# A change to a kernel

A Trainium2 kernel in raw Bass. Each change is traced through the code before it is run; then its result is given, and at the end why.

## The inputs

From the reference program:

~~~python
D_MODEL = 1024
BATCH = 1
SEQ = 512
DEPTH = 1
CHUNK = 64
QUERY_BLOCK = 2 * CHUNK
SB_HEADS = 8
SB_HEAD_DIM = 64
SB_WIDTH = SB_HEADS * SB_HEAD_DIM
CONV_GROUPS = 8
CONV_WIDTH = D_MODEL // 2
CONV_K = 3
N_BRANCHES = 2
IN_WIDTH = 3 * SB_WIDTH + 3 * CONV_WIDTH + N_BRANCHES * D_MODEL
PEER_HEADS = 8
PEER_QUERY_DIM = 256
PEER_HALF = PEER_QUERY_DIM // 2
N_KEYS = 128
N_EXPERTS = N_KEYS * N_KEYS
PEER_TOPK = 16
PEER_TOKEN_BLOCK = 128
RMS_EPS = 1e-6
kernel_name = 'hybrid_stickbreak_shortconv_peer'
_drawn_inputs = setup_inputs
def setup_inputs(seed: int = 0) -> dict:
    key = jax.random.key(seed)
    ks = jax.random.split(key, 16)
    f32 = jnp.float32
    nrm = lambda k, shape, s: jax.random.normal(k, shape, f32) * s
    return {
        'x': nrm(ks[0], (BATCH, SEQ, D_MODEL), 1.0),
        'norm_mix': 1.0 + nrm(ks[1], (DEPTH, D_MODEL), 0.02),
        'w_in': nrm(ks[2], (DEPTH, D_MODEL, IN_WIDTH), D_MODEL ** -0.5),
        'conv_w': nrm(ks[3], (DEPTH, CONV_K, 1, CONV_WIDTH), CONV_K ** -0.5),
        'conv_b': nrm(ks[4], (DEPTH, CONV_WIDTH), 0.01),
        'w_branch_a': nrm(ks[5], (DEPTH, SB_WIDTH, D_MODEL), SB_WIDTH ** -0.5),
        'w_branch_b': nrm(ks[6], (DEPTH, CONV_WIDTH, D_MODEL), CONV_WIDTH ** -0.5),
        'w_out': nrm(ks[7], (DEPTH, D_MODEL, D_MODEL), D_MODEL ** -0.5),
        'norm_ffn': 1.0 + nrm(ks[8], (DEPTH, D_MODEL), 0.02),
        'w_q': nrm(ks[9], (DEPTH, D_MODEL, PEER_HEADS * PEER_QUERY_DIM), D_MODEL ** -0.5),
        'sub_keys': nrm(ks[10], (DEPTH, PEER_HEADS, 2, N_KEYS, PEER_HALF), PEER_HALF ** -0.5),
        'expert_u': nrm(ks[11], (DEPTH, N_EXPERTS, D_MODEL), D_MODEL ** -0.5),
        'expert_v': nrm(ks[12], (DEPTH, N_EXPERTS, D_MODEL), PEER_HEADS ** -0.5),
        'final_norm': 1.0 + nrm(ks[13], (D_MODEL,), 0.02),
    }
def setup_inputs(seed=0):
    import zlib
    import numpy as np
    out = dict(_drawn_inputs(seed))
    spreads = {}
    factors = {'conv_b': 4.98, 'final_norm': 7.535, 'norm_ffn': 2.675}
    for name, (base, spread) in spreads.items():
        noise = np.random.default_rng([zlib.crc32(name.encode()), seed]).standard_normal(out[name].shape)
        drawn = base * np.exp(spread * noise) if base else spread * noise
        out[name] = __import__('jax').numpy.asarray(drawn.astype(out[name].dtype))
    for name, factor in factors.items():
        out[name] = (out[name] * factor).astype(out[name].dtype)
    return out
~~~

## The kernel

This version passes the check below. Parts that the changes do not touch are left out, as marked.

~~~python
from contextlib import ExitStack
import numpy as np
import concourse.bass as bass
from concourse import mybir
F = mybir.dt.float32
R = mybir.dt.float32r
U32 = mybir.dt.uint32
ALU = mybir.AluOpType
ACT = mybir.ActivationFunctionType
X = mybir.AxisListType.X
ds = bass.ds
P = 128
T = 512
D = 1024
NB = T // P
C = D // P
SBW = 512
CW = 512
HEADS = 8
PAIRS = HEADS // 2
HD = 64
CT = CW // P
KEYS = 128
LISTS = 16
TOPK = 16
# ... lines 26 to 29 left out
PRIMED = 1
# ... lines 31 to 33 left out
GB0 = GA0 + D
ROW = {0: 0, 1: 512, 3: 896, 2: 1024}
ZW = 1280
DB = NB - 1
DT = DB * P
# ... lines 39 to 51 stand in the diff
    ath = m.put("ath", 52, [P, PAIRS, T], R)
    atl = m.put("atl", 60, [P, PAIRS, T], R)
    cvh = m.put("cvh", 68, [P, CT, T], R)
    cvl = m.put("cvl", 76, [P, CT, T], R)
    mgh = m.put("mgh", 84, [P, C, T], R)
    mgl = m.put("mgl", 100, [P, C, T], R)
    xn = m.put("xn", 84, [P, NB, D])
    raw = [m.put(f"raw{i}", 116 + 4 * i, [P, C, P]) for i in range(3)]
    wh = [m.put(f"wh{i}", 128 + 4 * i, [P, C, P], R) for i in range(3)]
    wl = [m.put(f"wl{i}", 140 + 4 * i, [P, C, P], R) for i in range(3)]
# ... lines 62 to 75 left out
    ot = [m.put(f"ot{i}", 193 + 2 * i, [P, T]) for i in range(2)]
    keyT = m.put("keyT", 152, [P, LISTS, KEYS])
    key = m.put("key", 160, [P, LISTS, P])
# ... lines 79 to 84 stand in the diff
    ss = st[:, 0:2, :]
    var, rs, tmp = (st[:, i, :] for i in range(2, 5))
    pj = psum[0:3]
    zt = psum[3:6]
    av = psum[6]
    tp = psum[7]
    S = {n: sem(n) for n in (
# ... lines 92 to 97 left out
    w_hi = [sem(f"w_hi{i}") for i in range(3)]
    w_lo = [sem(f"w_lo{i}") for i in range(3)]
# ... lines 100 to 109 left out
    with nc.Block() as block:
        @block.sync
        def _(sp_):
            for free in (*w_lo, *(S[n] for n in ("t_used", "av_lo", "x_added", "s_out", "oT_full", "s_full"))):
                sp_.sem_inc(free, PRIMED)
            for b in range(NB):
                sp_.dma_start(acc[:, b, :], a["x"][0, b * P:(b + 1) * P, :]).then_inc(x_in[b], 16)
            for r0, n, src in ((0, C, a["norm_mix"][0].rearrange("(c p) -> c p", p=P)),
# ... lines 118 to 120 left out
                sp_.dma_start(rows[r0:r0 + n, :], src).then_inc(S["rows_in"], 16)
            sp_.dma_start(gain[:], a["norm_ffn"].broadcast_to([P, D])).then_inc(S["gain_in"], 16)
            def load(slot, r, src):
                sp_.wait_ge(S["rows_in"], 64)
# ... lines 125 to 148 stand in the diff
        @block.gpsimd
        def _(pool):
# ... lines 151 to 157 stand in the diff
                    (tri, ones, ALU.is_ge, 0.0, -1, 1),
                    (causal, ones, ALU.is_gt, 0.0, 1, -1),
                    (gap, zeros, ALU.is_gt, FAR, 1, -1)):
                last = nc.gpsimd.affine_select(out=out_[:], in_=in_[:], compare_op=op, fill=fill, base=0,
                                               pattern=[[step, P]], channel_multiplier=per)
            last.then_inc(S["consts"], 1)
            pool.wait_ge(S["consts"], 1)
            nc.gpsimd.tensor_copy(tri_r[:], tri[:])
            nc.gpsimd.tensor_copy(ones_r[:], ones[:]).then_inc(S["sum_consts"], 1)
            def split(slot, r):
                pool.wait_ge(w_hi[slot], r + 1)
                nc.gpsimd.tensor_tensor(wl[slot][:], raw[slot][:], wh[slot][:].bitcast(F),
                                        ALU.subtract).then_inc(w_lo[slot], 1)
# ... lines 171 to 180 left out
        def _(pe):
# ... lines 182 to 194 left out
            def norm_project(first, n0, r):
                ring = len(nb_ring)
# ... lines 197 to 326 left out
            def score_list(slot, i):
                pe.wait_ge(taken[slot], i + (L4 + C // 2 + 1))
                pe.wait_ge(S["s_out"], i * 2 + PRIMED)
                at = slice(i * 2 + slot, i * 2 + slot + 1) if isinstance(i, int) else ds(i * 2 + slot, 1)
# ... lines 331 to 345 left out
        def _(act):
            def squares(half, columns):
                for b in range(NB):
                    nc.scalar.activation(squared[:, b, columns], acc[:, b, columns], ACT.Square,
                                         accum_out=ss[:, half, b:b + 1]).then_inc(S["sq_done"], 1)
# ... lines 351 to 392 left out
            for b in range(NB):
                act.wait_ge(x_in[b], 16)
                nc.scalar.activation(squared[:, b, :], acc[:, b, :], ACT.Square,
                                     accum_out=ss[:, 0, b:b + 1]).then_inc(S["sq_done"], 1)
# ... lines 397 to 401 left out
            def conv_hi(t):
                at = slice(t, t + 1) if isinstance(t, int) else ds(t, 1)
# ... lines 404 to 433 left out
            def gated(r, c, before=None):
# ... lines 435 to 449 left out
                at = slice(c, c + 1) if isinstance(c, int) else ds(c, 1)
# ... lines 451 to 491 left out
        def _(dve):
# ... lines 493 to 532 left out
            def wide(mask):
# ... lines 534 to 560 left out
            def attention_lo(p):
                dve.wait_ge(S["av_hi"], p + 1)
                at = slice(p, p + 1) if isinstance(p, int) else ds(p, 1)
# ... lines 564 to 566 left out
            def convolve(t):
                def step(n, ins):
                    ins.then_inc(S["conv"], 1)
                    dve.wait_ge(S["conv"], t * 3 + n)
                cols = vecs[:, 16:32].rearrange("p (k t) -> p k t", k=4)
                at = slice(t, t + 1) if isinstance(t, int) else ds(t, 1)
# ... lines 573 to 631 left out
def rank_stage(nc, sem, m, score):
# ... lines 633 to 640 left out
    EACH = 33
    best8, rest8 = slice(0, 8), slice(8, 16)
    flat_c, flat_l = (t[:].rearrange("p u x y -> p u (x y)") for t in (cand, cleft))
    def rank(dve, g, k):
        if g < HEADS:
            of = [(SPARSE, g, 0), (0, g, 1)]
            both_best, both_picks = best[:, :, g, :], picks[:, :, g, :, :]
        else:
            b, h = 1 + (g - HEADS) // PAIRS, 2 * ((g - HEADS) % PAIRS)
            of = [(b, h, b - 1), (b, h + 1, b - 1)]
            both_best, both_picks = best[:, b - 1, h:h + 2, :], picks[:, b - 1, h:h + 2, :, :]
        v, n0 = nc.vector, EACH * g
        parts = [(i, q, score[:, b, 2 * h + q, :], picks[:, s, h, 2 + q, :]) for i, (b, h, s) in enumerate(of) for q in range(2)]
# ... lines 654 to 690 left out
        elif k == 10:
            dve.wait_ge(ranked, n0 + 29)
            for i in range(2):
                v.max_index(pos[:, i, rest8], bests[i][:, rest8], flat_l[:, i, :]).then_inc(ranked, 1)
        elif k == 11:
            dve.wait_ge(ranked, n0 + 31)
            v.tensor_single_scalar(both_picks[:, :, 0, :], pos[:], 4, ALU.logical_shift_right).then_inc(ranked, 1)
            v.tensor_single_scalar(both_picks[:, :, 1, :], pos[:], TOPK - 1, ALU.bitwise_and).then_inc(ranked, 1)
# ... lines 699 to 765 stand in the diff
    hv = hd.rearrange("i (r s) t -> i r s t", s=2)
# ... lines 767 to 781 stand in the diff
                    sp_.wait_ge(ut_full[s], r + PRIMED)
                    sp_.dma_start(raw[s][:].unsqueeze(1), uv[:, ds(r, 1), s, :]).then_inc(u_in[s], 16)
            def load_rows(s, at):
                sp_.dma_start(v_raw[s][:].rearrange("p j d -> p (j d)").unsqueeze(1), vv[:, at, :]).then_inc(v_in[s], 16)
# ... lines 786 to 808 stand in the diff
            for s in range(2):
                sp_.wait_ge(h_out[s], (HALF + PRIMED) * 16)
            with sp_.Fori(1, ROUNDS) as r:
                for s in range(2):
                    sp_.wait_ge(w_lo[s], r + PRIMED)
                    load_acts(s, ds(r * 2 + s, 1))
                    load_gates(s, ds(r * 2 + s, 1))
                    sp_.wait_ge(v_lo[s], r + PRIMED)
                    load_rows(s, ds(r * 2 + s, 1))
            for n, b in enumerate((SPARSE, *range(DB))):
                sp_.wait_ge(Z["normed"], n + 1)
                sp_.dma_start(out[0, b * P:(b + 1) * P, :], acc[:, b, :]).then_inc(Z["out"], 16)
            sp_.wait_ge(Z["out"], NB * 16)
        @block.tensor
# ... lines 823 to 831 stand in the diff
                pe.wait_ge(h_done[s], r + PRIMED)
                for c in range(C):
                    for n, (w, x) in enumerate(((uh, xh), (uh, xl), (ul, xh))):
                        last = nc.tensor.matmul(zb[s][:, 0:DT], w[s][:, c, :], x[:, c, 0:DT],
                                                start=(c == 0 and n == 0), stop=(c == C - 1 and n == 2))
                last.then_inc(u_mm[s], 1)
            def step(s, r, ahead=True):
# ... lines 839 to 877 stand in the diff
            step(1, HALF - 1, ahead=False)
            def down(s, r, first=False, final=False):
                pe.wait_ge(v_lo[s], r + 1 + PRIMED)
# ... lines 881 to 886 stand in the diff
                                                    v[s][:, j, half * T:(half + 1) * T],
                                                    start=(first and j == 0 and n == 0),
                                                    stop=(final and j == G4 - 1 and n == 2))
                    if final:
# ... lines 891 to 899 stand in the diff
                for s in range(2):
                    down(s, r)
            down(0, ROUNDS - 1)
            down(1, ROUNDS - 1, final=True)
        @block.scalar
        def _(act):
            def high(n):
# ... lines 907 to 913 stand in the diff
                act.wait_ge(h_out[s], r * 16 + PRIMED * 16)
                nc.scalar.activation(hb[s][:], zb[s][:, 0:DT], ACT.Gelu).then_inc(h_done[s], 1)
                act.wait_ge(h_done[s], r + 1 + PRIMED)
                act.dma_start(hv[:, r:r + 1, s, :], hb[s][:].unsqueeze(1)).then_inc(h_out[s], 16)
            def floats(b):
                act.wait_ge(ranked, EACH * {SPARSE: 8, 1: 12, 2: 16}[b])
                at = slice(0, 2) if b == SPARSE else slice(b - 1, b)
                nc.scalar.activation(pick_f[:, at], picks[:, at, :, 2:4, :], ACT.Copy).then_inc(S["picks_f"], 1)
            def exps(*blocks):
                nc.scalar.preload_act_table_set("exp_and_others")
                for b in blocks:
                    gates = sel[:, ORDER[b] % 2, 2, :]
# ... lines 926 to 948 stand in the diff
            def weights_hi(s, r):
                act.wait_ge(w_f[s], r + 1)
                nc.scalar.activation(wh[s][:], dh[s][:], ACT.Copy).then_inc(w_hi[s], 1)
            high(0)
            for n in range(STEPS):
                if n + 1 < STEPS:
                    high(n + 1)
# ... lines 956 to 983 stand in the diff
                    act.wait_ge(mm_done[s], r)
# ... lines 985 to 991 stand in the diff
            act.wait_ge(S["row_used"], 2 * SLOTS)
            norm(0, SPARSE)
            for b in range(DB):
                act.wait_ge(Z["added"], 2 * b + 2)
                norm(b + 1, b)
        @block.gpsimd
# ... lines 998 to 1009 stand in the diff
                pool.wait_ge(S["eq_hot"], ORDER[b] * 4 + p + 1)
# ... lines 1011 to 1028 stand in the diff
                if n == 6:
                    pool.wait_ge(S["index_ready"], 1)
                    for x in range(RING):
                        fetch(x)
# ... lines 1033 to 1053 stand in the diff
                of = picks[:, 0 if b == SPARSE or b == 1 else 1, half, q, :].unsqueeze(3)
                if p == 0:
                    dve.wait_ge(ranked, EACH * {SPARSE: 8, 0: 8, 1: 12, 2: 16}[b])
                if ORDER[b] * 4 + p >= 2:
                    dve.wait_ge(S["found"], ORDER[b] * 4 + p - 1)
                nc.vector.tensor_tensor(
                    eq[p % 2][:].rearrange("p (h k) x -> p h k x", h=HEADS // 2), of.broadcast_to([P, HEADS // 2, TOPK, TOPK]),
                    iota[:, 0:TOPK].unsqueeze(1).unsqueeze(1).broadcast_to([P, HEADS // 2, TOPK, TOPK]),
                    ALU.is_equal).then_inc(S["eq_hot"], 1)
            def found(b, p):
                half, q = slice(p // 2 * 64, p // 2 * 64 + 64), p % 2
                dve.wait_ge(S["eq_key"], ORDER[b] * 4 + p + 1)
                nc.vector.tensor_reduce(sel[:, ORDER[b] % 2, q, half], eq[p % 2][:], X, ALU.add).then_inc(S["found"], 1)
            def address():
# ... lines 1068 to 1118 stand in the diff
                else:
                    if x > SLOTS:
                        dve.wait_ge(S["row_used"], x)
                    nc.vector.scalar_tensor_tensor(acc3, at, weight[:, k:k + 1], acc3, ALU.mult, ALU.add).then_inc(S["row_used"], 1)
# ... lines 1123 to 1133 stand in the diff
                    for k in range(4 * n, 4 * n + 4):
                        rank(dve, HEADS - 1, k)
                elif n == 3:
                    nc.vector.scalar_tensor_tensor(x3, acc3, st[:, 3, SPARSE:SPARSE + 1], gain[:].rearrange("p (c f) -> p c f", c=C),
                                                   ALU.mult, ALU.mult).then_inc(S["x3_ready"], 1)
# ... lines 1139 to 1146 left out
                elif n == 5:
                    found(SPARSE, 2)
                    found(SPARSE, 3)
                    dve.wait_ge(S["x3_ready"], 1)
                    address()
                elif n == 7:
                    places(0, 0)
                    places(0, 1)
                    gate_out(SPARSE)
                elif n == 8:
                    for p in range(2):
                        found(0, p)
                        places(0, p + 2)
# ... lines 1160 to 1168 stand in the diff
                    elif t == 25:
                        gate_in(b)
                        places(b, 0)
                        places(b, 1)
                    elif t == 27:
                        for p in range(2):
                            found(b, p)
                            places(b, p + 2)
# ... lines 1177 to 1197 stand in the diff
                    nc.vector.tensor_tensor(weight[:], dots[:], gate3[:], ALU.mult).then_inc(S["weighed"], 1)
                    dve.wait_ge(S["weighed"], 2)
                for x in range(rows_done(127 + z - 1), rows_done(127 + z)):
# ... lines 1201 to 1230 left out
def layer(nc, a, out):
    ctx = ExitStack()
    with ctx:
        def sem(name):
            return ctx.enter_context(nc.semaphore(name))
        psum = ctx.enter_context(nc.psum_tensor("psum", [P, 8 * T], F))
        banks = [psum[:, i * T:(i + 1) * T] for i in range(8)]
        m = Map(nc, (nc.sbuf_base + 63) // 64 * 64)
        acc = m.put("acc", 0, [P, NB, D])
        sT = m.put("xTh", 16, [P, C, T], R), m.put("xTl", 32, [P, C, T], R)
        const = {n: m.put(n, 48 + i / 2, [P, P])
                 for i, n in enumerate(("ident", "iota", "tri", "ones", "causal", "gap"))}
        const["vecs"] = m.put("vecs", 51, [P, 32])
        score = m.put("score", 52, [P, NB, LISTS, KEYS])
# ... lines 1245 to 1257 stand in the diff
    import concourse.bacc as _bacc
    from concourse.bass_utils import run_bass_kernel_spmd as _run
    nc = _bacc.Bacc("TRN2", target_bir_lowering=False, num_devices=1)
# ... lines 1261 to 1269 left out
~~~

## The check

Each version is built for the chip and then run in the instruction-level simulator with its race detector on. The run must end, and the outputs must be finite and agree with the reference within bounds. A version can fail by a data race, a semaphore race, a deadlock, NaN or inf, wrong values, a read of memory that it has not written, or a refusal by the build. The simulator fills memory that was never written with NaN and refuses most reads of bytes that still belong to an earlier tile.

## Change 1, to the kernel above

~~~diff
--- before.py
+++ after.py
@@ -39,13 +39,14 @@
 SPARSE = NB - 1
 SLOTS = HEADS * TOPK
 STEPS = KEYS
-RING = 5
+RING, RING_D = 6, 7
+FILLS = 24
 class Map:
     def __init__(self, nc, base):
         self.nc, self.base = nc, base
     def put(self, name, kb, shape, dt=F):
         return self.nc.alloc_sbuf_tensor_at(name, shape, dt, offset=self.base + int(kb * KB))
-def mix_program(nc, sem, psum, m, a, acc, sT, const, u_raw, u_in, u_view, score, rank, gain, st):
+def mix_program(nc, sem, psum, m, a, acc, sT, const, u_raw, u_in, u_view, score, rank, gain, st, tcol, gd, zeroed):
     ident, iota, tri, ones, causal, gap, vecs = (const[k] for k in (
         "ident", "iota", "tri", "ones", "causal", "gap", "vecs"))
     xh, xl = sT
@@ -79,6 +80,7 @@
     rows = m.put("rows", 197, [32, P])
     zeros = m.put("zeros", 199, [P, P])
     count = m.put("count", 199.5, [P, P], U32)
+    token = m.put("token", 201, [P, DB], U32)
     squared = m.put("squared", 162, [P, NB, D])
     tri_r = m.put("tri_r", 200, [P, P], R)
     ones_r = m.put("ones_r", 200.5, [P, P], R)
@@ -125,24 +127,34 @@
                 sp_.wait_ge(w_lo[slot], r + PRIMED)
                 n = src.shape[1]
                 sp_.dma_start(raw[slot][:, 0:n, :], src).then_inc(raw_in[slot], 16)
+            cells = gd.rearrange("i j t -> i (j t)")
+            wide = KEYS * DT // FILLS
+            def fill(n):
+                sp_.dma_start(cells[:, ds(n * wide, wide)].rearrange("p (a x) -> p a x", x=P),
+                              zeros[:].unsqueeze(1).broadcast_to([P, wide // P, P])).then_inc(zeroed, 16)
+            sp_.wait_ge(S["consts"], 1)
             with sp_.Fori(0, PAIRS) as p:
                 for slot, f0 in enumerate((Q0, K0, V0)):
                     load(slot, p * 2, w_in[:, :, ds(p * P + f0, P)])
                 for slot, f0 in enumerate((CB0, CC0, CU0)):
                     load(slot, p * 2 + 1, w_in[:, :, ds(p * P + f0, P)])
+                fill(p)
             with sp_.Fori(0, C) as c:
                 load(0, c + 8, w_in[:, :, ds(c * P + GA0, P)])
                 load(1, c + 8, w_in[:, :, ds(c * P + GB0, P)])
                 load(2, c + 8, w_a[:, :, ds(c * P, P)])
                 sp_.dma_start(raw[2][:, 4:8, :], w_b[:, :, ds(c * P, P)]).then_inc(S["raw_b"], 16)
+                fill(c + PAIRS)
             sp_.wait_ge(S["av_hi"], PAIRS)
             sp_.dma_start(key[:], a["sub_keys"][0].rearrange("h q k c -> k (h q) c")).then_inc(S["key_in"], 16)
             with sp_.Fori(0, C // 2) as i:
                 for slot in range(2):
                     load(slot, i + L4, w_o[:, :, ds(i * 2 * P + slot * P, P)])
+                fill(i + (PAIRS + C))
             with sp_.Fori(0, LISTS // 2) as i:
                 for slot in range(2):
                     load(slot, i + (L4 + C // 2), w_q[:, :, ds(i * 2 * P + slot * P, P)])
+                fill(i + (PAIRS + C + C // 2))
             sp_.wait_ge(S["x_added"], C + PRIMED)
             for i in range(2):
                 sp_.dma_start(u_raw[i][:].unsqueeze(1), u_view[:, i:i + 1, :]).then_inc(u_in[i], 16)
@@ -151,7 +163,9 @@
             nc.gpsimd.memset(ones[:], 1.0)
             nc.gpsimd.memset(zeros[:], 0.0)
             nc.gpsimd.iota(count[:], pattern=[[1, P]], base=0, channel_multiplier=0).then_inc(S["made"], 1)
-            pool.wait_ge(S["made"], 1)
+            nc.gpsimd.iota(token[:], pattern=[[P, DB]], base=0, channel_multiplier=1).then_inc(S["made"], 1)
+            pool.wait_ge(S["made"], 2)
+            nc.gpsimd.tensor_copy(tcol[:], token[:])
             nc.gpsimd.tensor_copy(iota[:], count[:])
             for out_, in_, op, fill, step, per in (
                     (ident, zeros, ALU.not_equal, 1.0, -1, 1),
@@ -699,67 +713,65 @@
     return rank, ranked, EACH, best, picks
 G4 = 4
 ROUNDS = KEYS // G4 // 2
-FIRST, EVERY = 12, 34
-EACH_BLOCK = P // 8
-BATCHES = DT // 8
-def hot_step(k):
-    return FIRST + EVERY * (k // EACH_BLOCK) + 2 * (k % EACH_BLOCK) + 2
-HOT = {hot_step(k): k for k in range(BATCHES)}
-EVAC = {hot_step(k) + 1: k for k in range(BATCHES)}
-GATHER = {hot_step(k) + 3: k for k in range(BATCHES)}
-SEND = {hot_step(4 * q + 3) + 4: q for q in range(BATCHES // 4)}
+RANKED_FROM = {1: 12, 2: 46}
+def puts_done(n):
+    return min(DB * SLOTS, max(0, (n - 9) * 18 // 5))
 def rows_done(n):
     if n < 0:
         return 0
     if n < 128:
-        return min(max(0, n - 7), 4) + min(max(0, (n - 10) // 2), 32) + min(max(0, (n - 75) * 7 // 4), 56) + max(0, (n - 107) * 9 // 5)
+        return max(0, (n - 7) * 16 // 15)
     return rows_done(127) + (n - 127) * (2 * SLOTS - rows_done(127)) // (2 * ROUNDS)
-def experts_program(nc, sem, psum, m, a, acc, sT, const, score, rank_of, gain, st, hd, gd, raw, u_in, u_view, out):
+def ring_plan():
+    plan, users = [], {}
+    for x in range(2 * SLOTS):
+        k = x % RING if x < SLOTS else (x - SLOTS) % RING_D
+        before = users.setdefault(k, [])
+        plan.append((k, before[-1] + 1 if before else 0, len(before) + 1))
+        before.append(x)
+    return plan
+PLAN = ring_plan()
+def experts_program(nc, sem, psum, m, a, acc, sT, const, score, rank_of, gain, st, tcol, zeroed, hd, gd, raw, u_in, u_view, out):
     rank, ranked, EACH, best, picks = rank_of
     ident, iota = const["ident"], const["iota"]
     xh, xl = sT
     uh = [m.put(f"uh{i}", 84 + 4 * i, [P, C, P], R) for i in range(2)]
     ul = [m.put(f"ul{i}", 92 + 4 * i, [P, C, P], R) for i in range(2)]
     hb = [m.put(f"hb{i}", 108 + 1.5 * i, [P, DT]) for i in range(2)]
-    grid = m.put("grid", 112, [P, KEYS, 32])
-    parts = [m.put(f"parts{i}", 128 + 8 * i, [P, 8, 2, KEYS]) for i in range(2)]
-    hot = [m.put(f"hot{i}", 144 + 12 * i, [P, 8, 3, KEYS], R) for i in range(2)]
     sel = m.put("sel", 52, [P, 2, 3, HEADS * TOPK])
     total = m.put("total", 55, [P, 2, HEADS])
     pick_f = m.put("pick_f", 56, [P, 2, HEADS, 2, TOPK])
     eq = [m.put(f"eq{i}", 76 + 4 * i, [P, HEADS * TOPK // 2, TOPK]) for i in range(2)]
-    selT = m.put("selT", 180, [P, 2, DT])
-    gate_hi = m.put("gate_hi", 183, [P, DT], R)
-    gate_lo = m.put("gate_lo", 184.5, [P, DT])
+    place = m.put("place", 58, [P, HEADS * TOPK])
+    row_at = m.put("row_at", 184, [P, DB, SLOTS], U32)
+    gates = m.put("gates", 185.5, [P, DB, SLOTS])
     x3 = m.put("x3", 16, [P, C, T])[:, :, DT:T]
     acc3 = acc[:, SPARSE, :].rearrange("p (c f) -> p c f", c=C)
     index = m.put("index", 111, [P, SLOTS], U32)
     weight = m.put("weight", 111.5, [P, SLOTS])
-    dots = m.put("dots", 186, [P, SLOTS])
-    gate3 = m.put("gate3", 186.5, [P, SLOTS])
-    ring = [m.put(f"ring{i}", 187.75 + 4 * i, [P, D]) for i in range(RING)]
+    dots = m.put("dots", 187, [P, SLOTS])
+    gate3 = m.put("gate3", 51.5, [P, SLOTS])
+    ring = [m.put(f"ring{i}", kb, [P, D]) for i, kb in enumerate((187.75, 191.75, 195.75, 199.75, 203.75, 180, 104))]
     v_raw = [m.put(f"v_raw{i}", 52 + 16 * i, [P, G4, D]) for i in range(2)]
     vh = [m.put(f"vh{i}", kb, [P, G4, D], R) for i, kb in enumerate((112, 84))]
     vl = [m.put(f"vl{i}", kb, [P, G4, D], R) for i, kb in enumerate((128, 16))]
     dh = [m.put(f"dh{i}", kb, [P, G4, DT]) for i, kb in enumerate((144, 168))]
-    dg = [m.put(f"dg{i}", kb, [P, DT // 32, G4, 32]) for i, kb in enumerate((150, 174))]
+    dg = [m.put(f"dg{i}", kb, [P, G4, DT]) for i, kb in enumerate((150, 174))]
     wh = [m.put(f"dwh{i}", kb, [P, G4, DT], R) for i, kb in enumerate((156, 32))]
     wl = [m.put(f"dwl{i}", kb, [P, G4, DT], R) for i, kb in enumerate((162, 38))]
     fnorm = m.put("fnorm", 100, [P, D])
-    junk = m.put("junk", 180, [P, D])
     fst = m.put("fst", 44, [P, 4, NB])
     ss, var, rs, tmp = (fst[:, i, :] for i in range(4))
-    utp = psum[:, 0:2 * T]
+    utp = psum[:, 0:2 * T], psum[:, 6 * T:8 * T]
     zb = [psum[:, (4 + i) * T:(5 + i) * T] for i in range(2)]
-    gp = [psum[:, i * T:(i + 1) * T] for i in (6, 7, 2, 3)]
     sums = [psum[:, i * T:(i + 1) * T] for i in range(2 * DB)]
-    ut_full, ut_hi, ut_lo, u_mm, h_done, h_out, hot_ready, hot_key, g_full = (
-        [sem(f"{n}{i}") for i in range(2)] for n in (
-            "ut_full", "ut_hi", "ut_lo", "u_mm", "h_done", "h_out", "hot_ready", "hot_key", "g_full"))
+    ut_full, ut_hi, ut_lo, u_mm, h_done, h_out = (
+        [sem(f"{n}{i}") for i in range(2)] for n in ("ut_full", "ut_hi", "ut_lo", "u_mm", "h_done", "h_out"))
     S = {n: sem(n) for n in (
-        "picks_f eq_hot eq_key found index_ready exp_in exp_out gate_norm sel_ready selT_full selT_in gate_split hot_eq "
-        "g_evac g_sum g_out x3_ready row_used dot_act weighed").split()}
-    row_in = [sem(f"row_in{i}") for i in range(RING)]
+        "picks_f eq_hot eq_key found index_ready exp_in exp_out gate_norm placed rows_ready gates_ready "
+        "x3_ready row_used dot_act weighed").split()}
+    put_in = [sem(f"put_in{b}") for b in range(DB)]
+    row_in = [sem(f"row_in{i}") for i in range(RING_D)]
     v_in, dg_in, dh_in, v_hi, v_lo, w_f, w_hi, w_lo, mm_done = (
         [sem(f"d_{n}{i}") for i in range(2)] for n in ("v_in", "g_in", "h_in", "v_hi", "v_lo", "w_f", "w_hi", "w_lo", "mm_done"))
     Z = {n: sem("d_" + n) for n in "fn_in sum_full sq root vchain normed out var added".split()}
@@ -767,15 +779,16 @@
     uv = u_view.rearrange("i (r s) d -> i r s d", s=2)
     vv = a["expert_v"][0].rearrange("(i r j) d -> i r (j d)", r=KEYS // G4, j=G4)
     hg = hd.rearrange("i (r j) t -> i r (j t)", j=G4)
-    gv = gd.rearrange("b i (r x) -> i b r x", x=G4 * 32)
+    gv = gd.rearrange("i (r j) t -> i r (j t)", j=G4)
+    cells = gd.rearrange("i j (t o) -> (i j t) o", o=1)
     HALF = STEPS // 2
     ORDER = {SPARSE: 0, 0: 1, 1: 2, 2: 3}
     with nc.Block() as block:
         @block.sync
         def _(sp_):
-            for free in (*ut_full, *u_mm, *h_done, *g_full, S["g_evac"], S["g_sum"], *v_lo, *w_lo):
+            for free in (*ut_full, *u_mm, *h_done, *v_lo, *w_lo):
                 sp_.sem_inc(free, PRIMED)
-            for free in (*h_out, S["g_out"]):
+            for free in h_out:
                 sp_.sem_inc(free, PRIMED * 16)
             def load(r):
                 for s in range(2):
@@ -786,23 +799,25 @@
             def load_acts(s, at):
                 sp_.dma_start(dh[s][:].rearrange("p j t -> p (j t)").unsqueeze(1), hg[:, at, :]).then_inc(dh_in[s], 16)
             def load_gates(s, at):
-                sp_.dma_start(dg[s][:].rearrange("p b j n -> p b (j n)"),
-                              gv[:, :, at, :].rearrange("p b o x -> p b (o x)")).then_inc(dg_in[s], 16)
-            with sp_.Fori(1, HALF - 8) as r:
+                sp_.dma_start(dg[s][:].rearrange("p j t -> p (j t)").unsqueeze(1), gv[:, at, :]).then_inc(dg_in[s], 16)
+            with sp_.Fori(1, HALF - 18) as r:
                 load(r)
-            sp_.wait_ge(S["selT_full"], DB)
+            sp_.wait_ge(S["rows_ready"], DB)
+            sp_.wait_ge(S["gates_ready"], DB)
             load_rows(0, slice(0, 1))
-            with sp_.Fori(HALF - 8, HALF - 6) as r:
+            with sp_.Fori(HALF - 18, HALF - 14) as r:
                 load(r)
             load_rows(1, slice(1, 2))
-            with sp_.Fori(HALF - 6, HALF - 3) as r:
+            with sp_.Fori(HALF - 14, HALF - 2) as r:
                 load(r)
-            sp_.wait_ge(S["g_out"], (DT // 32 + PRIMED) * 16)
             for s in range(2):
                 load_acts(s, slice(s, s + 1))
+            with sp_.Fori(HALF - 2, HALF) as r:
+                load(r)
+            for b in range(DB):
+                sp_.wait_ge(put_in[b], 16 * SLOTS)
+            for s in range(2):
                 load_gates(s, slice(s, s + 1))
-            with sp_.Fori(HALF - 3, HALF) as r:
-                load(r)
             for s in range(2):
                 sp_.wait_ge(ut_full[s], HALF + PRIMED)
             sp_.dma_start(fnorm[:], a["final_norm"].unsqueeze(0).broadcast_to([P, D])).then_inc(Z["fn_in"], 16)
@@ -823,9 +838,9 @@
         def _(pe):
             def transposes(s, r):
                 pe.wait_ge(u_in[s], r * 16 + 16)
-                pe.wait_ge(ut_lo[1 - s], r + s)
+                pe.wait_ge(ut_lo[s], r)
                 for c in range(C):
-                    last = nc.tensor.transpose(utp[:, c * P:(c + 1) * P], raw[s][:, c * P:(c + 1) * P], ident[:])
+                    last = nc.tensor.transpose(utp[s][:, c * P:(c + 1) * P], raw[s][:, c * P:(c + 1) * P], ident[:])
                 last.then_inc(ut_full[s], 1)
             def products(s, r):
                 pe.wait_ge(ut_lo[s], r + 1)
@@ -839,39 +854,12 @@
                 if ahead:
                     transposes(1 - s, r + s)
                 products(s, r)
-            def turn(b):
-                pe.wait_ge(S["sel_ready"], b + 1)
-                pe.wait_ge(S["g_evac"], b * (P // 8) + PRIMED)
-                for n, bank in enumerate((gp[0][:, 0:P], gp[0][:, P:2 * P], gp[1][:, 0:P])):
-                    last = nc.tensor.transpose(bank, sel[:, ORDER[b] % 2, n, :], ident[:])
-                last.then_inc(S["selT_full"], 1)
-            def spread(s, r, k):
-                pe.wait_ge(hot_ready[s], r + 1)
-                pe.wait_ge(hot_key[s], r + 1)
-                pe.wait_ge(S["g_evac"], k + PRIMED)
-                for n in range(8):
-                    last = nc.tensor.matmul(gp[n // 2][:, n % 2 * 2 * P:(n % 2 + 1) * 2 * P], hot[s][:, n, 0, :],
-                                            hot[s][:, n, 1:3, :].rearrange("p g k -> p (g k)"), start=True, stop=True)
-                last.then_inc(g_full[s], 1)
             for c in range(C):
                 if c == 0:
                     pe.wait_ge(u_in[0], 16)
-                last = nc.tensor.transpose(utp[:, c * P:(c + 1) * P], raw[0][:, c * P:(c + 1) * P], ident[:])
+                last = nc.tensor.transpose(utp[0][:, c * P:(c + 1) * P], raw[0][:, c * P:(c + 1) * P], ident[:])
             last.then_inc(ut_full[0], 1)
-            with pe.Fori(0, FIRST // 2) as r:
-                for s in range(2):
-                    step(s, r)
-            for b in range(DB):
-                r0 = (FIRST + EVERY * b) // 2
-                step(0, r0)
-                turn(b)
-                step(1, r0)
-                with pe.Fori(b * 4, b * 4 + 4) as q:
-                    for j in range(4):
-                        for s in range(2):
-                            step(s, q * 4 + (FIRST // 2 + b + 1 + j))
-                        spread(j % 2, q * 2 + j // 2, q * 4 + j)
-            with pe.Fori((FIRST + EVERY * DB) // 2, HALF - 1) as r:
+            with pe.Fori(0, HALF - 1) as r:
                 for s in range(2):
                     step(s, r)
             step(0, HALF - 1)
@@ -881,6 +869,8 @@
                 pe.wait_ge(w_lo[s], r + 1 + PRIMED)
                 for k in range(2 * DB):
                     b, half = k // 2, k % 2
+                    if first and k >= 4:
+                        pe.wait_ge(h_done[k - 4], HALF + PRIMED)
                     for j in range(G4):
                         for n, (w, v) in enumerate(((wh, vh), (wh, vl), (wl, vh))):
                             last = nc.tensor.matmul(sums[k], w[s][:, j, b * P:(b + 1) * P],
@@ -891,9 +881,6 @@
                         last.then_inc(Z["sum_full"], 1)
                 if not final:
                     last.then_inc(mm_done[s], 1)
-            pe.wait_ge(S["g_evac"], BATCHES + PRIMED)
-            for s in range(2):
-                pe.wait_ge(h_done[s], HALF + PRIMED)
             down(0, 0, first=True)
             down(1, 0)
             with pe.Fori(1, ROUNDS - 1) as r:
@@ -907,7 +894,7 @@
                 s, r = n % 2, n // 2
                 act.wait_ge(ut_full[s], r + 1 + PRIMED)
                 act.wait_ge(u_mm[s], r + PRIMED)
-                nc.scalar.activation(uh[s][:].rearrange("p c f -> p (c f)"), utp, ACT.Copy).then_inc(ut_hi[s], 1)
+                nc.scalar.activation(uh[s][:].rearrange("p c f -> p (c f)"), utp[s], ACT.Copy).then_inc(ut_hi[s], 1)
             def gelu(n):
                 s, r = n % 2, n // 2
                 act.wait_ge(u_mm[s], r + 1 + PRIMED)
@@ -926,23 +913,6 @@
                     act.wait_ge(S["exp_in"], ORDER[b] + 1)
                     nc.scalar.activation(gates, gates, ACT.Exp).then_inc(S["exp_out"], 1)
                 nc.scalar.preload_act_table_set("gelu_and_others")
-            def keep(b):
-                act.wait_ge(S["selT_full"], b + 1)
-                nc.scalar.activation(selT[:, :, b * P:(b + 1) * P], gp[0][:, 0:2 * P].rearrange("p (q t) -> p q t", q=2),
-                                     ACT.Copy).then_inc(S["selT_in"], 1)
-            def evac(k):
-                s = k % 2
-                act.wait_ge(g_full[s], k // 2 + 1 + PRIMED)
-                if k >= 2:
-                    act.wait_ge(S["g_sum"], k - 1 + PRIMED)
-                for g in range(4):
-                    last = nc.scalar.activation(parts[s][:, 2 * g:2 * g + 2].rearrange("p n g k -> p (n g k)"),
-                                                gp[g], ACT.Copy)
-                last.then_inc(S["g_evac"], 1)
-            def send(q):
-                act.wait_ge(S["g_sum"], 4 * q + 4 + PRIMED)
-                act.dma_start(gd[:, :, :].rearrange("b p x -> p b x")[:, q:q + 1, :],
-                              grid[:].rearrange("p j n -> p (j n)").unsqueeze(1)).then_inc(S["g_out"], 16)
             def rows_hi(s, r):
                 act.wait_ge(v_in[s], r * 16 + 16)
                 nc.scalar.activation(vh[s][:], v_raw[s][:], ACT.Copy).then_inc(v_hi[s], 1)
@@ -956,28 +926,20 @@
                 gelu(n)
                 if n == 2:
                     floats(SPARSE)
-                for b in (1, 2):
-                    if n == FIRST + EVERY * b - 9:
+                for b, n0 in RANKED_FROM.items():
+                    if n == n0 + 25:
                         floats(b)
                 if n == 6:
                     exps(SPARSE, 0)
-                for b in (1, 2):
-                    if n == FIRST + EVERY * b - 4:
+                for b, n0 in RANKED_FROM.items():
+                    if n == n0 + 30:
                         exps(b)
-                if n in EVAC:
-                    evac(EVAC[n])
-                if n - FIRST in range(0, EVERY * DB, EVERY):
-                    keep((n - FIRST) // EVERY)
-                if n in SEND:
-                    send(SEND[n])
-                if n == STEPS - 4:
-                    act.wait_ge(S["g_out"], (DT // 32 + PRIMED) * 16)
-                    rows_hi(0, 0)
-                if n == STEPS - 2:
-                    weights_hi(0, 0)
+                for s in range(2):
+                    if n == 100 + 8 * s:
+                        rows_hi(s, 0)
+            weights_hi(0, 0)
             act.wait_ge(S["row_used"], SLOTS)
             nc.scalar.activation(dots[:], dots[:], ACT.Gelu).then_inc(S["dot_act"], 1)
-            rows_hi(1, 0)
             weights_hi(1, 0)
             for r in range(1, ROUNDS):
                 for s in range(2):
@@ -985,7 +947,7 @@
                     rows_hi(s, r)
                     weights_hi(s, r)
             def norm(n, b):
-                nc.scalar.activation(junk[:], acc[:, b, :], ACT.Square, accum_out=ss[:, b:b + 1]).then_inc(Z["sq"], 1)
+                nc.scalar.activation(psum[:, 6 * T:8 * T], acc[:, b, :], ACT.Square, accum_out=ss[:, b:b + 1]).then_inc(Z["sq"], 1)
                 act.wait_ge(Z["var"], n + 1)
                 nc.scalar.activation(rs[:, b:b + 1], var[:, b:b + 1], ACT.Sqrt).then_inc(Z["root"], 1)
             nc.scalar.preload_act_table_set("sqrt_and_others")
@@ -998,12 +960,15 @@
         def _(pool):
             tables = a["expert_u"][0], a["expert_v"][0]
             def fetch(x):
-                if x >= RING:
-                    pool.wait_ge(S["row_used"], x - RING + 1)
+                k, used, _ = PLAN[x]
+                if used:
+                    pool.wait_ge(S["row_used"], used)
+                if k == 5:
+                    pool.wait_ge(ut_full[1], HALF + PRIMED)
                 nc.gpsimd.indirect_dma_start(
-                    out=ring[x % RING][:], out_offset=None, in_=tables[x // SLOTS],
+                    out=ring[k][:], out_offset=None, in_=tables[x // SLOTS],
                     in_offset=bass.IndirectOffsetOnAxis(ap=index[:, x % SLOTS:x % SLOTS + 1], axis=0),
-                ).then_inc(row_in[x % RING], 16)
+                ).then_inc(row_in[k], 16)
             def keys(b, p):
                 half, q = slice(p // 2 * 4, p // 2 * 4 + 4), p % 2
                 pool.wait_ge(S["picks_f"], {SPARSE: 1, 0: 1, 1: 2, 2: 3}[b])
@@ -1011,18 +976,20 @@
                 view = eq[p % 2][:].rearrange("p (h k) x -> p h k x", h=HEADS // 2)
                 of = pick_f[:, 0 if b == SPARSE or b == 1 else 1, half, q, :].unsqueeze(2)
                 nc.gpsimd.tensor_tensor(view, view, of.broadcast_to([P, HEADS // 2, TOPK, TOPK]), ALU.mult).then_inc(S["eq_key"], 1)
-            def gather(k):
-                n0 = k % 4 * 8
-                pool.wait_ge(S["g_evac"], k + 1 + PRIMED)
-                if k % 4 == 0 and k:
-                    pool.wait_ge(S["g_out"], (k // 4 + PRIMED) * 16)
-                nc.gpsimd.tensor_tensor(grid[:, :, n0:n0 + 8].rearrange("p k n -> p n k"), parts[k % 2][:, :, 0, :],
-                                        parts[k % 2][:, :, 1, :], ALU.add).then_inc(S["g_sum"], 1)
-            def weights_lo(s, r):
-                pool.wait_ge(w_hi[s], r + 1)
-                nc.gpsimd.tensor_tensor(wl[s][:], dh[s][:], wh[s][:].bitcast(F), ALU.subtract).then_inc(w_lo[s], 1)
+            def put(x):
+                b, k = x // SLOTS, x % SLOTS
+                if x == 0:
+                    pool.wait_ge(zeroed, 16 * FILLS)
+                if k == 0:
+                    pool.wait_ge(S["rows_ready"], b + 1)
+                    pool.wait_ge(S["gates_ready"], b + 1)
+                elif k % TOPK == 0:
+                    pool.wait_ge(put_in[b], 16 * k)
+                nc.gpsimd.indirect_dma_start(
+                    out=cells, out_offset=bass.IndirectOffsetOnAxis(ap=row_at[:, b, k:k + 1], axis=0),
+                    in_=gates[:, b, k:k + 1], in_offset=None, compute_op=ALU.add).then_inc(put_in[b], 16)
             for n in range(STEPS):
-                for b, n0 in ((SPARSE, 3), (0, 7), (1, FIRST + EVERY - 8), (2, FIRST + 2 * EVERY - 8)):
+                for b, n0 in ((SPARSE, 3), (0, 7), *((b, at + 26) for b, at in RANKED_FROM.items())):
                     if n in (n0, n0 + 1):
                         keys(b, 2 * (n - n0))
                         keys(b, 2 * (n - n0) + 1)
@@ -1033,21 +1000,16 @@
                 elif n > 6:
                     for x in range(RING + rows_done(n - 2), RING + rows_done(n - 1)):
                         fetch(x)
-                if n in GATHER:
-                    gather(GATHER[n])
-            weights_lo(0, 0)
-            for z in range(1, 2 * ROUNDS):
-                weights_lo(z % 2, z // 2)
-                for x in range(RING + rows_done(127 + z - 2), min(2 * SLOTS, RING + rows_done(127 + z - 1))):
-                    fetch(x)
-            for x in range(RING + rows_done(127 + 2 * ROUNDS - 2), 2 * SLOTS):
+                for x in range(puts_done(n - 1), puts_done(n)):
+                    put(x)
+            for x in range(RING + rows_done(126), 2 * SLOTS):
                 fetch(x)
         @block.vector
         def _(dve):
             def low(n):
                 s, r = n % 2, n // 2
                 dve.wait_ge(ut_hi[s], r + 1)
-                nc.vector.tensor_tensor(ul[s][:].rearrange("p c f -> p (c f)"), utp,
+                nc.vector.tensor_tensor(ul[s][:].rearrange("p c f -> p (c f)"), utp[s],
                                         uh[s][:].rearrange("p c f -> p (c f)").bitcast(F), ALU.subtract).then_inc(ut_lo[s], 1)
             def places(b, p):
                 half, q = slice(p // 2 * 4, p // 2 * 4 + 4), p % 2
@@ -1068,51 +1030,34 @@
                 dve.wait_ge(S["found"], 4)
                 nc.vector.scalar_tensor_tensor(index[:], sel[:, 0, 0, :], float(KEYS), sel[:, 0, 1, :], ALU.mult,
                                                ALU.add).then_inc(S["index_ready"], 1)
+            def cells_of(b):
+                n = ORDER[b]
+                dve.wait_ge(S["found"], 4 * n + 4)
+                nc.vector.scalar_tensor_tensor(place[:], sel[:, n % 2, 0, :], float(KEYS), sel[:, n % 2, 1, :], ALU.mult,
+                                               ALU.add).then_inc(S["placed"], 1)
+                dve.wait_ge(S["placed"], b + 1)
+                nc.vector.tensor_scalar(row_at[:, b, :], place[:], float(DT), tcol[:, b:b + 1], ALU.mult,
+                                        ALU.add).then_inc(S["rows_ready"], 1)
             def gate_in(b):
-                gates = sel[:, ORDER[b] % 2, 2, :].rearrange("p (h k) -> p h k", h=HEADS)
+                raw_gates = sel[:, ORDER[b] % 2, 2, :].rearrange("p (h k) -> p h k", h=HEADS)
                 of = best[:, 0 if b == SPARSE or b == 1 else 1]
-                nc.vector.tensor_tensor(gates, of, of[:, :, 0:1].broadcast_to([P, HEADS, TOPK]), ALU.subtract).then_inc(S["exp_in"], 1)
+                nc.vector.tensor_tensor(raw_gates, of, of[:, :, 0:1].broadcast_to([P, HEADS, TOPK]), ALU.subtract).then_inc(S["exp_in"], 1)
             def gate_out(b):
                 n = ORDER[b]
-                gates = sel[:, n % 2, 2, :].rearrange("p (h k) -> p h k", h=HEADS)
+                raw_gates = sel[:, n % 2, 2, :].rearrange("p (h k) -> p h k", h=HEADS)
                 dve.wait_ge(S["exp_out"], n + 1)
-                nc.vector.tensor_reduce(total[:, 0, :], gates, X, ALU.add).then_inc(S["gate_norm"], 1)
+                nc.vector.tensor_reduce(total[:, 0, :], raw_gates, X, ALU.add).then_inc(S["gate_norm"], 1)
                 dve.wait_ge(S["gate_norm"], 2 * n + 1)
                 nc.vector.reciprocal(total[:, 1, :], total[:, 0, :]).then_inc(S["gate_norm"], 1)
                 dve.wait_ge(S["gate_norm"], 2 * n + 2)
-                to = gate3[:].rearrange("p (h k) -> p h k", h=HEADS) if b == SPARSE else gates
-                scaled = nc.vector.tensor_tensor(to, gates, total[:, 1, :].unsqueeze(2).broadcast_to([P, HEADS, TOPK]), ALU.mult)
-                if b != SPARSE:
-                    dve.wait_ge(S["found"], 4 * n + 4)
-                    scaled.then_inc(S["sel_ready"], 1)
-                else:
-                    scaled.then_inc(S["weighed"], 1)
-            def split_gates(b):
-                cols = slice(b * P, (b + 1) * P)
-                dve.wait_ge(S["selT_full"], b + 1)
-                nc.vector.tensor_copy(gate_hi[:, cols], gp[1][:, 0:P]).then_inc(S["gate_split"], 1)
-                dve.wait_ge(S["gate_split"], 2 * b + 1)
-                nc.vector.tensor_tensor(gate_lo[:, cols], gp[1][:, 0:P], gate_hi[:, cols].bitcast(F), ALU.subtract).then_inc(S["gate_split"], 1)
-                dve.wait_ge(S["gate_split"], 2 * b + 2)
-                dve.wait_ge(S["selT_in"], b + 1)
-            def hot_hi(k):
-                s, cols = k % 2, slice(8 * k, 8 * k + 8)
-                one, hi, low_ = (hot[s][:, :, i, :] for i in range(3))
-                keys_ = iota[:].unsqueeze(1).broadcast_to([P, 8, KEYS])
-                dve.wait_ge(g_full[s], k // 2 + PRIMED)
-                nc.vector.tensor_tensor(low_, selT[:, 1, cols].unsqueeze(2).broadcast_to([P, 8, KEYS]), keys_,
-                                        ALU.is_equal).then_inc(S["hot_eq"], 1)
-                nc.vector.tensor_tensor(one, selT[:, 0, cols].unsqueeze(2).broadcast_to([P, 8, KEYS]), keys_, ALU.is_equal)
-                dve.wait_ge(S["hot_eq"], k + 1)
-                nc.vector.tensor_tensor(hi, low_.bitcast(F), gate_hi[:, cols].bitcast(F).unsqueeze(2).broadcast_to([P, 8, KEYS]),
-                                        ALU.mult).then_inc(hot_ready[s], 1)
-                dve.wait_ge(hot_ready[s], k // 2 + 1)
-                nc.vector.tensor_tensor(low_, low_.bitcast(F), gate_lo[:, cols].unsqueeze(2).broadcast_to([P, 8, KEYS]),
-                                        ALU.mult).then_inc(hot_key[s], 1)
+                to, ready = (gate3[:], S["weighed"]) if b == SPARSE else (gates[:, b, :], S["gates_ready"])
+                nc.vector.tensor_tensor(to.rearrange("p (h k) -> p h k", h=HEADS), raw_gates,
+                                        total[:, 1, :].unsqueeze(2).broadcast_to([P, HEADS, TOPK]), ALU.mult).then_inc(ready, 1)
             def row(x):
-                at = ring[x % RING][:].rearrange("p (c f) -> p c f", c=C)
+                slot, _, uses = PLAN[x]
+                at = ring[slot][:].rearrange("p (c f) -> p c f", c=C)
                 k = x % SLOTS
-                dve.wait_ge(row_in[x % RING], x // RING * 16 + 16)
+                dve.wait_ge(row_in[slot], uses * 16)
                 if x < SLOTS:
                     nc.vector.scalar_tensor_tensor(at, at, 1.0, x3, ALU.mult, ALU.mult,
                                                    accum_out=dots[:, k:k + 1]).then_inc(S["row_used"], 1)
@@ -1123,11 +1068,13 @@
             def rows_lo(s, r):
                 dve.wait_ge(v_hi[s], r + 1)
                 nc.vector.tensor_tensor(vl[s][:], v_raw[s][:], vh[s][:].bitcast(F), ALU.subtract).then_inc(v_lo[s], 1)
+            def weights_lo(s, r):
+                dve.wait_ge(w_hi[s], r + 1)
+                nc.vector.tensor_tensor(wl[s][:], dh[s][:], wh[s][:].bitcast(F), ALU.subtract).then_inc(w_lo[s], 1)
             def weights(s, r):
                 dve.wait_ge(dh_in[s], r * 16 + 16)
                 dve.wait_ge(dg_in[s], r * 16 + 16)
-                w = dh[s][:].rearrange("p j (b n) -> p j b n", n=32)
-                nc.vector.tensor_tensor(w, w, dg[s][:].rearrange("p b j n -> p j b n"), ALU.mult).then_inc(w_f[s], 1)
+                nc.vector.tensor_tensor(dh[s][:], dh[s][:], dg[s][:], ALU.mult).then_inc(w_f[s], 1)
             for n in range(STEPS):
                 low(n)
                 if n < 3:
@@ -1160,9 +1107,10 @@
                 elif n == 9:
                     found(0, 2)
                     found(0, 3)
+                    cells_of(0)
                     gate_out(0)
-                for b in (1, 2):
-                    t = n - (FIRST + EVERY * b - 34)
+                for b, n0 in RANKED_FROM.items():
+                    t = n - n0
                     if 0 <= t < 24:
                         for i in range(2 * t, 2 * t + 2):
                             rank(dve, 4 + 4 * b + i // 12, i % 12)
@@ -1177,21 +1125,21 @@
                     elif t == 29:
                         found(b, 2)
                         found(b, 3)
+                        cells_of(b)
                     elif t == 32:
                         gate_out(b)
-                if n - FIRST - 1 in range(0, EVERY * DB, EVERY):
-                    split_gates((n - FIRST - 1) // EVERY)
-                if n in HOT:
-                    hot_hi(HOT[n])
                 for x in range(rows_done(n - 1), rows_done(n)):
                     row(x)
-                if n == STEPS - 3:
-                    weights(0, 0)
-                if n == STEPS - 2:
-                    rows_lo(0, 0)
+                for s in range(2):
+                    if n == 102 + 8 * s:
+                        rows_lo(s, 0)
+            weights(0, 0)
+            weights_lo(0, 0)
             for z in range(1, 2 * ROUNDS):
                 weights(z % 2, z // 2)
-                rows_lo(z % 2, z // 2)
+                if z > 1:
+                    rows_lo(z % 2, z // 2)
+                weights_lo(z % 2, z // 2)
                 if z == 1:
                     dve.wait_ge(S["dot_act"], 1)
                     dve.wait_ge(S["weighed"], 1)
@@ -1245,13 +1193,15 @@
         st = m.put("st", 198, [P, 5, NB])
         gain = m.put("gain", 203.75, [P, D])
         hd = nc.dram_tensor("expert_act", (P, KEYS, DT), F).ap()
-        gd = nc.dram_tensor("expert_gate", (DT // 32, P, KEYS * 32), F).ap()
+        gd = nc.dram_tensor("expert_gate", (P, KEYS, DT), F).ap()
+        tcol = m.put("tcol", 51.25, [P, DB])
         u_raw = [m.put(f"u_raw{i}", 100 + 4 * i, [P, D]) for i in range(2)]
         u_in = [sem(f"u_in{i}") for i in range(2)]
         u_view = a["expert_u"][0].rearrange("(i j) d -> i j d", j=KEYS)
+        zeroed = sem("zeroed")
         rank_of = rank_stage(nc, sem, m, score)
-        mix_program(nc, sem, banks, m, a, acc, sT, const, u_raw, u_in, u_view, score, rank_of[0], gain, st)
-        experts_program(nc, sem, psum, m, a, acc, sT, const, score, rank_of, gain, st, hd, gd, u_raw, u_in, u_view, out)
+        mix_program(nc, sem, banks, m, a, acc, sT, const, u_raw, u_in, u_view, score, rank_of[0], gain, st, tcol, gd, zeroed)
+        experts_program(nc, sem, psum, m, a, acc, sT, const, score, rank_of, gain, st, tcol, zeroed, hd, gd, u_raw, u_in, u_view, out)
 _INS = ["x", "norm_mix", "w_in", "conv_w", "conv_b", "w_branch_a", "w_branch_b", "w_out", "norm_ffn", "w_q",
         "sub_keys", "expert_u", "expert_v", "final_norm"]
 def kernel(**inputs):
~~~

### Trace

1. Hunks in order.
 - Constants: `RING, RING_D = 6, 7`; `FILLS = 24`.
 - Mix: new tile `token` at 201; new `fill` DMAs from `zeros` into DRAM `gd`, counted by `zeroed`; a sync wait on `consts`; pool `iota` into `token`, copied to `tcol`.
 - Tables: HOT/EVAC/GATHER/SEND removed; `RANKED_FROM`, `puts_done`, a new `rows_done` and `ring_plan` added.
 - Expert buffers: grid/parts/hot/selT removed; `place`, `row_at`, `gates` added; `gate3` and `dots` moved; seven ring slots; `utp` becomes two PSUM pairs (banks 0-1 and 6-7).
 - Sync: load split points changed; waits on `rows_ready`, `gates_ready`, `put_in`.
 - PE: `turn` and `spread` removed; `down` waits on `h_done` for k of 4 and 5.
 - ACT: keep/evac/send removed; `rows_hi` for both slots at n = 100 and 108; norm writes its junk to PSUM banks 6-7.
 - Pool: `fetch` follows `PLAN` with a `k == 5` wait; `put` replaces `gather`; `weights_lo` moves to DVE.
 - DVE: `cells_of` added; split_gates and hot_hi removed; gates written to their own tile.
 - Layer: `gd` reshaped to (P, KEYS, DT); `tcol` at 51.25; `zeroed` created.

2. Fill counts. `wide = KEYS * DT // FILLS` = 128*384/24 = 2048, i.e. 16 runs of 128. The loops issue 4 + 8 + 4 + 8 = 24 fills with starts 0..3, 4..11, 12..15, 16..23. These cover all 49152 columns, and `pool.wait_ge(zeroed, 16 * FILLS)` waits for all 24 before the first put. Coverage and count agree.

3. Is `zeros` still being read when its bytes are reused? `zeros` is at 199 to 199.5; ring slot 2 is at 195.75 to 199.75. `fetch(2)` at pool n = 6 precedes the `zeroed` wait, since the first put comes at n = 10: `puts_done(10)` = 18//5 = 3. An indirect ordering exists: the `u_raw` loads are issued on the sync queue after the last fill, and `low(0)` on DVE, which is ahead of `index_ready`, follows from `u_in[0]` reaching 16. The Trainium skill's DMA page says the semaphore write lands after every earlier write of that SDMA engine; with 128 partitions both transfers use all 16 engines. So the fills have physically finished before `fetch(2)`. Whether the race detector credits that order is not shown. This remains a weak suspicion.

4. Addresses. `place` = first*128 + second; `row_at` = place*384 + tcol, with `tcol` = p + 128*b. The maximum is 16384*384 - 1 = 6291455, below 2^24, so fp32 is exact. `gd` as (i, j, t) gives the same flat number, and `vv` and `hg` use the same i and j. Within one put each partition has its own token, so no index repeats. Within a head the 16 experts differ; across heads `elif k % TOPK == 0: pool.wait_ge(put_in[b], 16 * k)` serialises; across blocks the tokens differ. The accumulation closes.

5. Space and tile overlap. `row_at` 184 to 185.5, `gates` 185.5 to 187, `dots` 187 to 187.5, ring slot 0 from 187.75. `gate3` 51.5 to 52 sits after `vecs` (51 to 51.125) and `tcol` (51.25). `place` at 58 lies in block 0's scores, whose ranking is finished by the `EACH * 8` wait ahead of `places(0, ...)`. No clash in the printed lines.

6. PSUM. `utp[1]` uses banks 6-7, freed by the removed `gp`. `zb` stays in banks 4-5. The sums for k = 4 and 5 share banks with `zb[0]` and `zb[1]`, covered by `pe.wait_ge(h_done[k - 4], HALF + PRIMED)`. The sums in banks 0-3 start after `w_lo` and `v_lo`, which DVE raises after its last `low`, so `utp[0]` has been read by then.

7. `ring_plan`. For x < 128, k = x % 6; from x = 128, k = (x - 128) % 7. x = 5 gives (5, 0, 1): slot 5, no previous user. x = 134 is the first use of slot 6: 134 - 128 = 6. The slot offsets in order are 187.75, 191.75, 195.75, 199.75, 203.75, 180, 104. So index 5 is at 180 and index 6 is at 104.

8. Which slot needs the guard? `u_raw[1]` is at 100 + 4 = 104, 4 KiB long, so ring index 6 is the slot sharing bytes with the expert-u input. Yet `fetch` holds `if k == 5: pool.wait_ge(ut_full[1], HALF + PRIMED)`. Slot 6 has no such wait, and slot 5 has one it does not need. Can the early slot-5 wait be met when it is reached?

9. Pool by hand. At n = 3 and 4, `keys(SPARSE, 0..3)` bring `eq_key` to 4. At n = 6 it waits for `index_ready` and runs `for x in range(RING): fetch(x)` with x = 0..5. x = 0..4 issue. x = 5 has k = 5, so pool waits for `ut_full[1] >= 64 + 1 = 65`. The sync engine primes `ut_full[1]` with 1; each `transposes(1, r)` adds 1. All 64 odd transposes must therefore finish while pool sits at n = 6.

10. DVE by hand. n = 5 passes: `found(SPARSE, 2)` and `(SPARSE, 3)` need `eq_key` 3 and 4, which exist, and `address()` raises `index_ready`. n = 7 issues `places(0, 0)` and `places(0, 1)`, whose waits on `found` are already met. At n = 8, after `low(8)`, `found(0, 0)` waits for `eq_key >= 1*4 + 0 + 1 = 5`. The fifth increment is `keys(0, 0)`, issued by pool at n = 7, behind its blocked `fetch(5)`. DVE therefore stops at n = 8.

11. Does PE get to 64 anyway? `transposes(s, r)` has `pe.wait_ge(ut_lo[s], r)`, and `ut_lo` is raised only by DVE's `low`. After `low(8)`, `ut_lo[0]` = 5 and `ut_lo[1]` = 4. So `transposes(1, 4)` may pass and `transposes(1, 5)` may not; `ut_full[1]` ends near 6. No other printed instruction raises it. Pool waits on PE, PE on DVE, DVE on pool: a closed cycle on every schedule.

12. Remaining places. Slot 6's write at 104 lacks its direct guard, but the program never gets to x = 134. `rows_done(8)` = 1, so `row(0)` lies behind the stuck `found`. `weights_lo` and `rows_lo` are later still. The zeros reuse of step 3 comes a few instructions earlier, but has a physical ordering through the queue.

13. Forecast. The certain fault is the pool's wait for `ut_full[1] >= 65` at `fetch(5)`, at n = 6, on a count that needs DVE to pass n = 8, which needs pool to pass n = 7. It ranks above the uncertain zeros/ring overlap. The run is expected to hang.

Verdict before the run: it deadlocks (chance of passing: 3 in 100).

### Result

The version deadlocked.

~~~text
DeadlockException: Deadlock detected!
simulate(): machine quiescent with 17 timeline(s) still parked — deadlock:
  core 0 I-2726: parked on SemWait { wait: SyncWait { sync_type: semaphore, id: 178, ant_name: Some("ut_lo1"), wait_mode: sem_ge_reg, wait_value: None, wait_reg: Some("PE_tmp_2683") }, receive_overhead_ns: 12 }
  core 0 I-3359: parked on SemWait { wait: SyncWait { sync_type: semaphore, id: 180, ant_name: Some("u_mm1"), wait_mode: sem_ge_imm, wait_value: Some(6), wait_reg: None }, receive_overhead_ns: 4 }
  core 0 I-4525: parked on SemWait { wait: SyncWait { sync_type: semaphore, id: 174, ant_name: Some("ut_full1"), wait_mode: sem_ge_imm, wait_value: Some(65), wait_reg: None }, receive_overhead_ns: 8 }
  core 0 I-6874: parked on SemWait { wait: SyncWait { sync_type: semaphore, id: 187, ant_name: Some("eq_key"), wait_mode: sem_ge_imm, wait_value: Some(5), wait_reg: None }, receive_overhead_ns: 7 }
[cut]
~~~

## Trying a fix

Steps 8 to 11 found it: I-4525 is `ut_full1` at 65, I-6874 `eq_key` at 5; the rest is cut. The guard belongs to slot 6, over `u_raw[1]`. Likewise, early `rows_hi(1, 0)` and `rows_lo(1, 0)` overwrite live `uh`/`ul` (84-100) and `xh` (16-32); both must follow the last products.

~~~diff
--- before.py
+++ after.py
@@ -935,10 +935,10 @@
                     if n == n0 + 30:
                         exps(b)
-                for s in range(2):
-                    if n == 100 + 8 * s:
-                        rows_hi(s, 0)
+                if n == 100:
+                    rows_hi(0, 0)
             weights_hi(0, 0)
             act.wait_ge(S["row_used"], SLOTS)
             nc.scalar.activation(dots[:], dots[:], ACT.Gelu).then_inc(S["dot_act"], 1)
+            rows_hi(1, 0)
             weights_hi(1, 0)
             for r in range(1, ROUNDS):
@@ -964,5 +964,5 @@
                 if used:
                     pool.wait_ge(S["row_used"], used)
-                if k == 5:
+                if k == 6:
                     pool.wait_ge(ut_full[1], HALF + PRIMED)
                 nc.gpsimd.indirect_dma_start(
@@ -1131,13 +1131,11 @@
                 for x in range(rows_done(n - 1), rows_done(n)):
                     row(x)
-                for s in range(2):
-                    if n == 102 + 8 * s:
-                        rows_lo(s, 0)
+                if n == 102:
+                    rows_lo(0, 0)
             weights(0, 0)
             weights_lo(0, 0)
             for z in range(1, 2 * ROUNDS):
                 weights(z % 2, z // 2)
-                if z > 1:
-                    rows_lo(z % 2, z // 2)
+                rows_lo(z % 2, z // 2)
                 weights_lo(z % 2, z // 2)
                 if z == 1:
~~~

Slot 6 is first fetched at x = 134, after pool's loop and every put, so its wait for 65 needs nothing from pool. `rows_hi(1, 0)` now follows ACT's last `u_mm` waits, and `rows_lo(1, 0)` follows it through `v_hi` and DVE's last read of `x3`. Counts per slot stay unchanged. The main risk is what the deadlock hid: the accumulating puts under the race detector, and left-out tiles near the reused bytes. Chance of passing: 72 in 100.

The patched version passed the check.

The run confirms that the cycle is gone; the patched version was not run on a chip. It cures the deadlock by tying the wait to slot 6. Slot 1's early row split is given up: `rows_hi(1, 0)` and `rows_lo(1, 0)` go back behind the step loop, while slot 0's stays at n = 100 and 102. No run tested those moves alone. "both must follow the last products" holds only while `vh[1]` and `vl[1]` keep these addresses.

## Why change 1 failed

Pool executes its stream in order, so a wait placed in it delays all later pool work. Before the change `fetch` waited only for `row_used`, and no ring slot lay over `u_raw`. On a chip the same wait could never be met, so it would hang too (not run).

The second fault, seen in the code and not in a run, has its own rule: a tile may be written over another only after the last read and the last write of the old tile in those bytes. Before the change `rows_hi(1, 0)` and `rows_lo(1, 0)` stood behind the step loop.

The trace in hindsight. Steps 8 to 11 decided it.

Step 5, "No clash in the printed lines", is false: `vh[1]` at 84 to 100 covers `uh` and `ul`, and change 1 has `rows_hi(1, 0)` write it at n = 108; `vl[1]` at 16 to 32 covers `xTh`, with its write at n = 110. The step loop still uses both. The patched version keeps the addresses and makes both writes after that loop.

Step 6, "`w_lo` and `v_lo`, which DVE raises after its last `low`", is false for `v_lo`: change 1 has `rows_lo(0, 0)` at n = 102 and `rows_lo(1, 0)` at n = 110, and the patched version keeps the first. Its conclusion stands: `weights_lo(0, 0)` comes after the loop, and `products(0, HALF - 1)`, ahead of `down` on PE, already waits for `ut_lo[0]` at 64, the last `low` on `utp[0]`.

Slot 6's missing guard, noted in step 12, is present in the patched version. Step 3's doubt about `zeros` drew no complaint there, although its lines were left as they were.

To carry over. When a guard is tied to one slot number of a ring, match that number to the slot's address and first use, then check whether the guarded wait comes ahead of work on the same queue that its own condition needs. When a write is moved earlier, look up what else still lives at its address.
